# A change to a kernel

A Trainium2 kernel in Tile. Each change is traced through the code before it is run; then its result is given, and at the end why.

## The inputs

From the reference program:

~~~python
D_MODEL = 1024
BATCH = 1
SEQ = 2048
DEPTH = 1
DEC_BATCH = 1
DEC_SEQ = 64
PAST_LEN = 4096
CHUNK = 64
D_MIX = D_MODEL
D_DELTA = D_MIX // 2
D_POOL = D_MIX - D_DELTA
N_DHEADS = 4
HEAD_DIM = D_DELTA // N_DHEADS
D_QKV = 3 * D_DELTA
CONV_W = 4
POOL_WINDOWS = (2, 4, 8, 16)
N_POOL_GROUPS = len(POOL_WINDOWS)
POOL_GROUP = D_POOL // N_POOL_GROUPS
POOL_HIST = max(POOL_WINDOWS) - 1
D_IN = D_QKV + D_DELTA + 2 * N_DHEADS + D_POOL
D_FF = -(-8 * D_MODEL // (3 * 256)) * 256
EPS = 1e-6
kernel_name = "hybrid_gdn_pool_stream_step"
_drawn_inputs = setup_inputs
def setup_inputs(seed: int = 0) -> dict:
    key = jax.random.key(seed)
    ks = jax.random.split(key, 24)
    nrm = lambda k, shape, s: jax.random.normal(k, shape, jnp.float32) * s
    dt = jnp.exp(jax.random.uniform(ks[8], (DEPTH, N_DHEADS), jnp.float32, np.log(1e-3), np.log(0.1)))
    return {
        "x_prompt": nrm(ks[0], (BATCH, SEQ, D_MODEL), 1.0),
        "x_sample": nrm(ks[1], (DEC_BATCH, DEC_SEQ, D_MODEL), 1.0),
        "state_conv": nrm(ks[2], (DEPTH, DEC_BATCH, CONV_W - 1, D_QKV), 1.0),
        "state_delta": nrm(ks[3], (DEPTH, DEC_BATCH, N_DHEADS, HEAD_DIM, HEAD_DIM), 0.3),
        "state_pool": nrm(ks[4], (DEPTH, DEC_BATCH, POOL_HIST, D_POOL), 1.0),
        "norm1_w": 1.0 + nrm(ks[5], (DEPTH, D_MODEL), 0.05),
        "w_in": nrm(ks[6], (DEPTH, D_MODEL, D_IN), D_MODEL ** -0.5),
        "conv_w": nrm(ks[7], (DEPTH, CONV_W, D_QKV), CONV_W ** -0.5),
        "a_log": jnp.log(jax.random.uniform(ks[9], (DEPTH, N_DHEADS), jnp.float32, 1.0, 16.0)),
        "dt_bias": dt + jnp.log(-jnp.expm1(-dt)),
        "onorm_w": 1.0 + nrm(ks[10], (DEPTH, HEAD_DIM), 0.05),
        "pool_w": nrm(ks[11], (DEPTH, N_POOL_GROUPS, POOL_GROUP, POOL_GROUP), POOL_GROUP ** -0.5),
        "pool_scale": 1.0 + nrm(ks[12], (DEPTH, D_POOL), 0.1),
        "w_out": nrm(ks[13], (DEPTH, D_MIX, D_MODEL), D_MIX ** -0.5),
        "norm2_w": 1.0 + nrm(ks[14], (DEPTH, D_MODEL), 0.05),
        "w_gate": nrm(ks[15], (DEPTH, D_MODEL, D_FF), D_MODEL ** -0.5),
        "w_up": nrm(ks[16], (DEPTH, D_MODEL, D_FF), D_MODEL ** -0.5),
        "w_down": nrm(ks[17], (DEPTH, D_FF, D_MODEL), D_FF ** -0.5),
        "normf_w": 1.0 + nrm(ks[18], (D_MODEL,), 0.05),
    }
def setup_inputs(seed=0):
    import zlib
    import numpy as np
    out = dict(_drawn_inputs(seed))
    spreads = {}
    factors = {'onorm_w': 2.68}
    for name, (base, spread) in spreads.items():
        noise = np.random.default_rng([zlib.crc32(name.encode()), seed]).standard_normal(out[name].shape)
        drawn = base * np.exp(spread * noise) if base else spread * noise
        out[name] = __import__('jax').numpy.asarray(drawn.astype(out[name].dtype))
    for name, factor in factors.items():
        out[name] = (out[name] * factor).astype(out[name].dtype)
    return out
~~~

## The kernel

This version passes the check below. Parts that the changes do not touch are left out, as marked.

~~~python
from contextlib import ExitStack
import concourse.bass as bass
import concourse.tile as tile
from concourse import mybir
from concourse._compat import with_exitstack
F16 = mybir.dt.float16
BF16 = mybir.dt.bfloat16
F32 = mybir.dt.float32
F32R = mybir.dt.float32r
AF = mybir.ActivationFunctionType
ALU = mybir.AluOpType
PSUM = bass.MemoryType.PSUM
DRAM = bass.MemoryType.DRAM
P = 128
D = 1024
KT = D // P
SEQ = 2048
DEC = 64
NTOK = SEQ + DEC
C = 128
NF = 22
EPS = 1e-6
NH = 4
WIN = (2, 4, 8, 16)
HP = 15
PB = (512, 512, 512, 512)
NB = tuple(n + (DEC if j == 0 else 0) for j, n in enumerate(PB))
T0 = tuple(sum(NB[:j]) for j in range(len(NB)))
NBLK = len(PB)
MB = max(NB)
SO = PB[0] + 3
PSO = PB[0] + HP
NB2 = 3
TB2 = NTOK // NB2
N2 = TB2 // 2
YX = PB[0] + 3 + DEC
PX = PB[0] + 2 * HP + DEC
SUBS2 = ((0, N2), (N2, N2))
FGROUPS = (4, 4, 4, 4, 3, 3)
FW = ("11", "S2", "12", "S1", "S4", "S3", "22")
FH = ("11", "T2", "21", "T1", "22", "T3", "T4")
OUT_AFTER = 1
@with_exitstack
def hybrid_kernel(ctx, tc, a, o):
    nc = tc.nc
    act = nc.scalar.activation
    tt = nc.vector.tensor_tensor
    ts = nc.vector.tensor_scalar
    stt = nc.vector.scalar_tensor_tensor
    clock = {"pe": 0.0}
    chains = []
    def cost(n, dt):
        clock["pe"] += n * (1.67e-3 if dt == F32 else 0.427e-3) + 0.005
    def mm(out, lhsT, rhs, start, stop):
        nc.tensor.matmul(out, lhsT, rhs, start=start, stop=stop)
        n = 1
        for d in out.shape[1:]:
            n *= d
        cost(n, rhs.dtype)
    def transpose(out, in_, identity):
        nc.tensor.transpose(out, in_, identity)
        cost(out.shape[-1], F16)
    class Chain:
        def __init__(self, gen, after=0.0):
            self.gen, self.at, self.gate, self.done = gen, clock["pe"] + after, None, False
            chains.append(self)
        def step(self):
            try:
                r = next(self.gen)
            except StopIteration:
                self.done = True
                chains.remove(self)
                return
            if callable(r):
                self.gate, r = r, 0.0
            self.at = clock["pe"] + r
        def wait(self):
            drain(lambda: self.done)
        def runnable(self):
            if self.gate is not None and self.gate():
                self.gate = None
            return self.gate is None
    def pump():
        for c in list(chains):
            if c.runnable() and c.at <= clock["pe"]:
                c.step()
    def drain(until=lambda: False):
        while chains and not until():
            c = min((c for c in chains if c.runnable()), key=lambda c: c.at)
            if c.at > clock["pe"]:
                clock["lost"] = clock.get("lost", 0) + c.at - clock["pe"]
                clock["pe"] = c.at
            c.step()
    nc.scalar.preload_act_table_set("natural_log_exp_and_others")
    cpool = ctx.enter_context(tc.tile_pool(name="cpool", bufs=1))
    wpool = ctx.enter_context(tc.tile_pool(name="wpool", bufs=1))
    opool = ctx.enter_context(tc.tile_pool(name="opool", bufs=1))
    dpool = ctx.enter_context(tc.tile_pool(name="dpool", bufs=1, space=DRAM))
    pp1 = ExitStack()
    psp = pp1.enter_context(tc.tile_pool(name="psp", bufs=1, space=PSUM))
    psq = {}
    bp = ctx.enter_context(tc.tile_pool(name="bp", bufs=1))
    p1 = ExitStack()
    cp1 = p1.enter_context(tc.tile_pool(name="cp1", bufs=1))
    gp = p1.enter_context(tc.tile_pool(name="gp", bufs=1))
    x2d = dpool.tile([KT, P, NTOK], F32, tag="x2d", name="x2d")
    hpd = dpool.tile([NB2, 7, 4, P, N2], F32, tag="hpd", name="hpd")
    def psmm(name):
        if psq:
            return psg(name)
        return psp.tile([P, 512], F32, tag="mm", name=name, bufs=PSM)
    def psg(name):
        if psq:
            return psq["pool"].tile([P, 512], F32, tag="b", name=name, bufs=8)
        return psp.tile([P, 512], F32, tag="g", name=name, bufs=8 - PSM)
    x0 = [opool.tile([P, 4, NB[0]], F32, tag="op", name=f"x0_{i}", bufs=2) for i in range(2)]
    S0 = (0, NB[0] // 2), (NB[0] // 2, NB[0] // 2)
    for lo, n in S0:
        for i in range(2):
            nc.sync.dma_start(out=x0[i][:, :, lo : lo + n],
                              in_=a["xT"][4 * i : 4 * i + 4, :, lo : lo + n].rearrange("k p t -> p k t"))
    CW = a["consts"].shape[1]
    consts = cp1.tile([P, CW], F32, tag="consts", name="consts")
    ones = cpool.tile([P, P], F32, tag="ones", name="ones")
    nc.vector.memset(ones, 1.0)
    epsc = cpool.tile([P, 1], F32, tag="epsc", name="epsc")
    nc.vector.memset(epsc, EPS)
    onec = cpool.tile([P, 1], F32, tag="onec", name="onec")
    nc.vector.memset(onec, 1.0)
    qeps = cpool.tile([P, 1], F32, tag="qeps", name="qeps")
    nc.vector.memset(qeps, P * EPS * EPS)
    nw = cpool.tile([P, 3 * KT], F32, tag="nw", name="nw")
    nc.sync.dma_start(out=nw, in_=a["nw"])
    n1w, n2w, nfw = (nw[:, i * KT : (i + 1) * KT] for i in range(3))
    plan = []
    for j in range(NBLK):
        win = [("win", m) for m in range(21)]
        at = 5 + 4 * OUT_AFTER
        plan += win[:at] + ([("wout", m) for m in range(KT)] if j else []) + win[at:]
    plan += [("wout", m) for m in range(KT)] + [("wout3", 0)]
    groups, f0 = [], 0
    for G in FGROUPS:
        groups.append((f0, G))
        f0 += G
    order = []
    for b in range(NB2):
        for f in range(NF):
            order.append(("gu", b, f))
        for gi, (f0, G) in enumerate(groups):
            order.insert(order.index(("gu", b, f0 + G)) + 1 if gi < len(groups) - 2 else len(order), ("dn", b, gi))
    for op in order:
        if op[0] == "gu":
            plan.append(("gu", op[2]))
        else:
            plan += [("dn", m, *groups[op[2]]) for m in range(KT)]
    ready = []
    state = {"at": 0}
    wq = {}
    def wtiles(nm, second=False):
        pool, x = (wq["pool"], "2") if second else (wpool, "")
        at = state["at"]
        return (lambda: pool.tile([P, 512], F32, tag="wraw" + x, name=f"wr{nm}_{at}", bufs=3 if second else 4),
                lambda: pool.tile([P, 2, 512], F32R, tag="wsp" + x, name=f"ws{nm}_{at}", bufs=4))
    def wsplit(t, raw, n=512, eng=None):
        nc.scalar.copy(t[:, 0, :n], raw[:, :n])
        (eng or nc.vector).tensor_tensor(out=t[:, 1, :n], in0=raw[:, :n], in1=t[:, 0, :n].bitcast(F32), op=ALU.subtract)
    def prep():
        key = plan[state["at"]]
        state["at"] += 1
        if key[0] in ("win", "wout", "wout3"):
            parts = []
            for i in range(2):
                raw, t = (f() for f in wtiles(f"p{i}"))
                if key[0] == "wout3":
                    nc.sync.dma_start(out=raw.rearrange("p (m c) -> p m c", c=P),
                                      in_=a["wout"][4 * i : 4 * i + 4, :, 3 * P : 4 * P].rearrange("m p c -> p m c"))
                else:
                    nc.sync.dma_start(out=raw, in_=a[key[0]][key[1]][:, 512 * i : 512 * i + 512])
                wsplit(t, raw)
                parts.append(t)
        elif key[0] == "dn":
            _, m, f0, G = key
            raw, parts = (f() for f in wtiles("d", m % 2 == 0))
            nc.sync.dma_start(out=raw[:, : G * P], in_=a["wd"][m][:, f0 * P : (f0 + G) * P])
            wsplit(parts, raw, G * P, nc.gpsimd if m in DPOOL else nc.vector)
        else:
            parts = prep_strassen(key)
        ready.append((key, parts))
    def prep_strassen(key):
        q = {f"{i}{j}": a[nm][key[1]][:, (j - 1) * 512 : j * 512]
             for i, nm in ((1, "wg"), (2, "wu")) for j in (1, 2)}
        raw = {}
        for nm, src in (("11", "11"), ("S1", "21"), ("22", "22"), ("12", "12")):
            raw[nm] = wtiles(nm)[0]()
            nc.sync.dma_start(out=raw[nm], in_=q[src])
        for nm in ("S3", "S2", "S4"):
            raw[nm] = wtiles(nm, True)[0]()
        gt = nc.gpsimd.tensor_tensor
        gt(out=raw["S3"], in0=raw["11"], in1=raw["S1"], op=ALU.subtract)
        gt(out=raw["S1"], in0=raw["S1"], in1=raw["22"], op=ALU.add)
        gt(out=raw["S2"], in0=raw["S1"], in1=raw["11"], op=ALU.subtract)
        gt(out=raw["S4"], in0=raw["12"], in1=raw["S2"], op=ALU.subtract)
        t = {}
        for i, nm in enumerate(FW):
            t[nm] = wtiles(nm, i % 2 == 1)[1]()
            wsplit(t[nm], raw[nm], 512, nc.gpsimd if nm in WPOOL else nc.vector)
        return t
    def weights_ahead():
        while state["at"] < len(plan) and len(ready) < AHEAD + 1:
            if plan[state["at"]][0] in ("gu", "dn") and not wq:
                return
            prep()
    def weights(*key):
        weights_ahead()
        k, hl = ready.pop(0)
        assert k == key, (k, key)
        return hl
    def dense(ps, w, acts, lo, n, at=lambda k: (k // 4, k % 4)):
        for i, (k, t) in enumerate(acts):
            wp, c = at(k)
            ks = slice(c * P, (c + 1) * P)
            for q, (wi, ai) in enumerate(((0, 0), (0, 1), (1, 0))):
                mm(ps[:, :n], w[wp][:, wi, ks], t[:, ai, lo : lo + n],
                   start=(i == 0 and q == 0), stop=(i == len(acts) - 1 and q == 2))
            pump()
    def product(nm, w, acts):
        ps = psg(nm)[:, :N2]
        for i, t in enumerate(acts):
            ks = slice(i * P, (i + 1) * P)
            for q, (wi, ai) in enumerate(((0, 0), (0, 1), (1, 0))):
                mm(ps, w[:, wi, ks], t[:, ai, :], start=(i == 0 and q == 0), stop=(i == len(acts) - 1 and q == 2))
            pump()
        return ps
    def split(dst, sl, src):
        nc.scalar.copy(dst[:, 0, sl], src)
        tt(dst[:, 1, sl], src, dst[:, 0, sl].bitcast(F32), ALU.subtract)
    class Block:
        def __init__(self, j):
            self.j, self.t0, self.NB, self.PB = j, T0[j], NB[j], PB[j]
            self.dec = j == 0
            self.o = None
            self.nch = self.PB // C
            self.subs = S0 if self.dec else ((0, self.NB),)
            def segs(sample):
                if not self.dec:
                    return [(0, 0, self.PB, 0)]
                cut = S0[1][0]
                return [(0, 0, cut, 0), (1, 0, self.PB - cut, cut), (1, self.PB - cut, DEC, sample)]
# ... lines 249 to 251 left out
    def stream_x(src, nm, t0, width):
        def get(k, lo, n):
            t = wpool.tile([P, 512], F32, tag="xs", name=f"{nm}{k}_{t0 + lo}", bufs=4)
            nc.sync.dma_start(out=t[:, :n], in_=src[k, :, t0 + lo : t0 + lo + n])
            return t[:, :n]
        return get
    def rstd_pe(tag, r, src, subs, pool, ttag, tbufs):
        for lo, n in subs:
            rs = r[:, lo : lo + n]
            ps = psg(f"rp{tag}{lo}")
            for k in range(KT):
                sq = pool.tile([P, n], F32, tag=ttag, name=f"sq{k}{tag}{lo}", bufs=tbufs)
                act(sq[:, :n], src(k, lo, n), AF.Square)
                mm(ps[:, :n], ones, sq[:, :n], start=k == 0, stop=k == KT - 1)
            act(rs, ps[:, :n], AF.Ln, bias=epsc, scale=1.0 / D)
            act(rs, rs, AF.Exp, scale=-0.5)
            yield (lo, n)
    def rstd(tag, r, src, subs, pool, ttag, tbufs, eng):
        for lo, n in subs:
            rs = r[:, lo : lo + n]
            for k in range(KT):
                x = src(k, lo, n)
                if k == 0:
                    act(rs, x, AF.Square)
                else:
                    sq = pool.tile([P, n], F32, tag=ttag, name=f"sq{k}{tag}{lo}", bufs=tbufs)
                    act(sq[:, :n], x, AF.Square)
                    eng.tensor_tensor(out=rs, in0=rs, in1=sq[:, :n], op=ALU.add)
                yield LAT_STAT
            yield 3 * LAT_STAT
            ps = psg(f"rp{tag}{lo}")
            mm(ps[:, :n], ones, rs, start=True, stop=True)
            act(rs, ps[:, :n], AF.Ln, bias=epsc, scale=1.0 / D)
            act(rs, rs, AF.Exp, scale=-0.5)
    def run(gen):
        for _ in gen:
            pass
    from_x0 = lambda k, lo, n: x0[k // 4][:, k % 4, lo : lo + n]
    def norm_stats(B):
        B.r = cpool.tile([P, TB2], F32, tag="r", name=f"rn{B.j}")
        if B.j == 0:
            B.stats = rstd_pe("n1_0", B.r, from_x0, S0, gp, "ext", 4)
        else:
            Chain(rstd(f"n1_{B.j}", B.r, stream_x(a["xT"], "xa", B.t0, B.NB), [(0, B.NB)], gp, "ext", 4, nc.gpsimd))
    def norm_apply(B):
        hh = [bp.tile([P, 4, 2, MB], F32R, tag=f"h{i}", name=f"h{i}_{B.j}") for i in range(2)]
        B.h = [(k, hh[k // 4][:, k % 4]) for k in range(KT)]
        src = stream_x(a["xT"], "xb", B.t0, B.NB)
        for lo, n in B.stats if B.j == 0 else [(0, B.NB)]:
            for k in range(KT):
                t = from_x0(k, lo, n) if B.j == 0 else src(k, lo, n)
                stt(t, t, n1w[:, k : k + 1], B.r[:, lo : lo + n], ALU.mult, ALU.mult)
                split(B.h[k][1], slice(lo, lo + n), t)
    def project(B, m):
        w = weights("win", m)
        out = []
        for lo, n in B.subs:
            ps = psmm(f"pp{B.j}_{m}_{lo}")
            dense(ps, w, B.h, lo, n)
            out.append(ps)
        return out
    B = Block(0)
    norm_stats(B)
    norm_apply(B)
    weights_ahead()
    nc.sync.dma_start(out=consts, in_=a["consts"])
    names = {}
    at = 0
    for nm, w in CONSTS:
# ... lines 321 to 329 left out
    sphist = names["spool"].rearrange("p (m t) -> p m t", t=HP)
    Ss = names["sdelta"].rearrange("p (h v) -> p h v", v=P)
    coef = cp1.tile([64, 1], F32, tag="coef", name="coef")
    act(coef, alog, AF.Exp)
    ts(coef, coef, -1.0, None, ALU.mult)
    selp = cp1.tile([64, 4, 1], F32R, tag="selp", name="selp")
    nc.vector.tensor_copy(selp, names["sel"][:64].unsqueeze(2))
    seln = cp1.tile([64, 4, 1], F32R, tag="seln", name="seln")
    ts(seln, names["sel"][:64].unsqueeze(2), -1.0, None, ALU.mult)
    lm_f = gp.tile([P, 8, P], F32, tag="w2", name="lm_f", bufs=2)
    nc.sync.dma_start(out=lm_f, in_=a["lmask"])
    lmask = cp1.tile([P, 7, P], F16, tag="lmask", name="lmask")
    nc.vector.tensor_copy(lmask, lm_f[:, :7])
    negm = cp1.tile([P, P], BF16, tag="negm", name="negm")
    nc.vector.tensor_copy(negm, lm_f[:, 7])
    id16 = cp1.tile([P, P], F16, tag="id16", name="id16")
    nc.vector.tensor_copy(id16, ident)
    idbf = cp1.tile([P, P], BF16, tag="idbf", name="idbf")
    nc.vector.tensor_copy(idbf, ident)
    chist = cp1.tile([P, 12, 3], F32, tag="chist", name="chist")
    nc.vector.memset(chist, 0.0)
    phist = cp1.tile([P, 4, HP], F32, tag="phist", name="phist")
    nc.vector.memset(phist, 0.0)
    Sp = cp1.tile([P, NH, P], F32, tag="Sp", name="Sp")
    nc.vector.memset(Sp, 0.0)
    def bc(t, nch, n):
        return t.unsqueeze(1).to_broadcast([t.shape[0], nch, n])
    class Gdn:
        def __init__(self, tag, B, h, Yqk, Yvz, off, n, nch, c0, S, otok):
            self.tag, self.B, self.h, self.Yqk, self.Yvz = tag, B, h, Yqk, Yvz
            self.off, self.n, self.nch, self.c0, self.S, self.otok = off, n, nch, c0, S, otok
            self.small = "s" if n < C else ""
            self.prior, self.done, self.front_done = None, False, False
            self.W = n * nch
        def gt(self, shape, dt, t, bufs=1, n=""):
            return gp.tile(shape, dt, tag=t + self.small, name=f"{t}{n}_{self.tag}", bufs=2 if t == "osq" else 1 if self.small else bufs)
        def big(self, dt, t, bufs=1, n=""):
            return self.gt([P, 1, DEC] if self.small else [P, 4, C], dt, t, bufs, n)
        def three(self, ps):
            return ps[: self.n, : self.W].rearrange("p (c n) -> p c n", n=self.n)
        def front(self):
            tag, h, n, nch, off, W, c0, B = self.tag, self.h, self.n, self.nch, self.off, self.W, self.c0, self.B
            Yqk, gt, big, three = self.Yqk, self.gt, self.big, self.three
            EC, Ghl = B.EC, B.Ghl
            sl = slice(off, off + W)
            cs = slice(0, nch)
            ksq = gt([P, 2, DEC] if self.small else [P, 2, YX], F32, "w2", 2)
            act(ksq[:, 0, :W], Yqk[:, 1, sl], AF.Square)
            yield 1.5
            kn = self.kn = gt([P, 3, 4], F32, "kn", 3)
# ... lines 380 to 390 left out
            EG = big(F32, "T32", n="g")
            act(EG[:, cs], gb[:, :W].rearrange("p (c n) -> p c n", n=n), AF.Exp)
            EL = self.EL = gt([P, 4, 1], F32, "EL", 3)
# ... lines 394 to 404 left out
            U = big(F32, "Gst")
# ... lines 406 to 419 left out
            T = V = None
            nlev = n.bit_length() - 1
            for l in range(nlev):
# ... lines 423 to 448 left out
                T, V = Tn, Vn
                yield LAT_TV
            F = big(F32, "F")
# ... lines 452 to 457 left out
            X = V
            for i in range(2):
# ... lines 460 to 466 left out
                X = Xn
# ... lines 468 to 519 left out
        def all(self):
            yield from self.front()
            self.front_done = True
            if self.prior is not None:
                yield lambda: self.prior.done
            yield from self.seq()
            self.done = True
    def rows(B):
        j, YW, nch = B.j, B.YW, B.nch
        Ghl = B.Ghl = gp.tile([64, SO + P], F32R, tag="Ghl", name=f"Ghl{j}", bufs=2)
        EC = B.EC = gp.tile([P, 5, 12], F32, tag="EC", name=f"EC{j}", bufs=2)
        xr = gp.tile([64, YX], F32, tag="w2", name=f"xr{j}", bufs=2)
        er = gp.tile([64, YX], F32, tag="w2", name=f"er{j}", bufs=2)
# ... lines 533 to 541 left out
        Rt = gp.tile([96, YX], F32, tag="w2", name=f"Rt{j}", bufs=2)
        nc.gpsimd.memset(Rt[64:96], 0.0)
        ts(Rt[:64, :YW], er[:, :YW], coef, None, ALU.mult)
        chunks = [(c * C, C) for c in range(nch)] + ([(SO, DEC)] if B.dec else [])
        for lo, n in chunks:
            nc.vector.tensor_tensor_scan(Rt[0:4, lo : lo + n], ones[0:4, :n], Rt[0:4, lo : lo + n], 0.0,
                                         ALU.mult, ALU.add)
        for c, (lo, n) in enumerate(chunks):
            ts(Rt[64:68, lo : lo + n], Rt[0:4, lo : lo + n], Rt[0:4, lo + n - 1 : lo + n], -1.0,
# ... lines 551 to 555 left out
        if B.dec:
            act(EC[:DEC, nch, :], pc[:DEC, 12 * nch : 12 * nch + 12], AF.Exp)
            nc.vector.memset(Ghl.bitcast(F32), 0.0)
        nc.vector.tensor_copy(Ghl[0:32, :YW], Rt[0:32, :YW])
        tt(Ghl[32:64, :YW], Rt[0:32, :YW], Ghl[0:32, :YW].bitcast(F32), ALU.subtract)
    def head_project(B, h):
        j, YW = B.j, B.YW
        if len(heads) > 1:
            drain(lambda: all(g.done for g in heads[-2]))
        Yqk = gp.tile([P, 2, YX], F32, tag="Yqk", name=f"Yqk{j}_{h}", bufs=2)
        Yvz = gp.tile([P, 2, YX], F32, tag="Yvz", name=f"Yvz{j}_{h}", bufs=2)
        Yi = [Yqk[:, 0], Yqk[:, 1], Yvz[:, 0], Yvz[:, 1]]
        if B.dec:
            nc.gpsimd.memset(Yi[3][:, B.PB : SO], 0.0)
        for i in range(3):
            m = 4 * i + h
            ext = gp.tile([P, PX], F32, tag="ext", name=f"ext{j}_{m}", bufs=4)
            nc.gpsimd.tensor_copy(ext[:, 0:3], chist[:, m, :])
            if B.dec:
                nc.gpsimd.tensor_copy(ext[:, SO : SO + 3], schist[:, m, :])
            pp = project(B, 1 + 4 * h + i)
            for p, b, n, dst in B.segs:
                nc.scalar.copy(ext[:, 3 + dst : 3 + dst + n], pp[p][:, b : b + n])
            nc.gpsimd.tensor_copy(chist[:, m, :], ext[:, B.PB : B.PB + 3])
            if B.dec:
                nc.sync.dma_start(out=o["csamp"][m], in_=ext[:, SO + DEC : SO + DEC + 3])
            ts(Yi[i][:, :YW], ext[:, 0:YW], convw[:, m, 0:1], None, ALU.mult)
            for t in range(1, 4):
                stt(Yi[i][:, :YW], ext[:, t : t + YW], convw[:, m, t : t + 1], Yi[i][:, :YW], ALU.mult, ALU.add)
        pp = project(B, 4 + 4 * h)
        for p, b, n, dst in B.segs:
            nc.scalar.copy(Yi[3][:, dst : dst + n], pp[p][:, b : b + n])
        for nm, Yt in (("a", Yqk), ("b", Yvz)):
            E = gp.tile([P, 2, YX], F32, tag="w2", name=f"E{nm}{B.j}_{h}", bufs=2)
            act(E[:, :, :YW], Yt[:, :, :YW], AF.Exp, scale=-1.0)
            act(E[:, :, :YW], E[:, :, :YW], AF.Ln, bias=onec)
            act(E[:, :, :YW], E[:, :, :YW], AF.Exp, scale=-1.0)
            tt(Yt[:, :, :YW], Yt[:, :, :YW], E[:, :, :YW], ALU.mult)
        out = [Gdn(f"p{j}_{h}", B, h, Yqk, Yvz, 0, C, B.nch, 0, Sp, 0)]
        if B.dec:
            out.append(Gdn(f"s{j}_{h}", B, h, Yqk, Yvz, SO, DEC, 1, B.nch, Ss, B.PB))
        return out
    def pool_group(B, g, pp):
        j, PW, win = B.j, B.PW, WIN[g]
        pe = gp.tile([P, PX], F32, tag="ext", name=f"pe{j}_{g}", bufs=4)
        nc.gpsimd.tensor_copy(pe[:, 0:HP], phist[:, g, :])
        if B.dec:
            nc.gpsimd.tensor_copy(pe[:, PSO : PSO + HP], sphist[:, g, :])
        for p, b, n, dst in B.psegs:
            nc.scalar.copy(pe[:, HP + dst : HP + dst + n], pp[p][:, b : b + n])
        nc.gpsimd.tensor_copy(phist[:, g, :], pe[:, B.PB : B.PB + HP])
        if B.dec:
            nc.sync.dma_start(out=o["psamp"][g], in_=pe[:, PSO + DEC : PSO + DEC + HP])
        cur, step = pe, 1
        while step < win:
            nx = gp.tile([P, PX], F32, tag="pw", name=f"pw{j}_{g}_{step}", bufs=2)
            lo = 2 * step - 1
            nc.gpsimd.tensor_tensor(out=nx[:, lo:PW], in0=cur[:, lo:PW], in1=cur[:, lo - step : PW - step],
                                    op=ALU.add)
            cur, step = nx, 2 * step
        dd = gp.tile([P, PX], F32, tag="pw", name=f"pd{j}_{g}", bufs=2)
        stt(dd[:, HP:PW], cur[:, HP:PW], 1.0 / win, pe[:, HP:PW], ALU.mult, ALU.subtract)
        if j == 0:
            tt(dd[:, HP : HP + 16], cur[:, HP : HP + 16], pcnt[:, g, :], ALU.mult)
            tt(dd[:, HP : HP + 16], dd[:, HP : HP + 16], pe[:, HP : HP + 16], ALU.subtract)
        yield 8.0
        yield lambda: B.o is not None
        for s0, sn, dst in [(0, B.PB, 0)] + ([(B.PB, DEC, PSO)] if B.dec else []):
            ps = psg(f"pq{j}_{g}_{s0}")
            mm(ps[:, :sn], poolw[:, g, :], dd[:, HP + dst : HP + dst + sn], start=True, stop=True)
            ot = B.o[4 + g]
            act(ot[:, 0, s0 : s0 + sn], ps[:, :sn], AF.Copy, scale=psc[:, g : g + 1])
            stt(ot[:, 1, s0 : s0 + sn], ps[:, :sn], psc[:, g : g + 1],
                ot[:, 0, s0 : s0 + sn].bitcast(F32), ALU.mult, ALU.subtract)
    def new_o(B):
        four = [opool.tile([P, 4, 2, MB], F32R, tag="op", name=f"op{k}_{B.j}", bufs=2) for k in range(2)]
        B.o = [four[k // 4][:, k % 4] for k in range(KT)]
    def out_proj(B):
        src = stream_x(a["xT"], "xc", B.t0, B.NB)
        for m in range(KT):
            w = weights("wout", m)
            for lo, n in B.subs:
                x = src(m, lo, n)
                ps = psmm(f"pz{B.j}_{m}_{lo}")
                dense(ps, w, list(enumerate(B.o)), lo, n)
                tt(x, ps[:, :n], x, ALU.add)
                nc.sync.dma_start(out=x2d[m, :, B.t0 + lo : B.t0 + lo + n], in_=x)
    def stats2(b, pool, tag, tbufs):
        r = cpool.tile([P, TB2], F32, tag="r", name=f"r{b}")
        src = stream_x(x2d, f"xd{b}_", TB2 * b, TB2)
        yield from rstd(f"n2_{b}", r, src, SUBS2, pool, tag, tbufs, nc.gpsimd)
        yield 2.0
        gt = nc.gpsimd.tensor_tensor
        def put(nm, k, t):
            nc.sync.dma_start(out=hpd[b, FH.index(nm), k], in_=t)
        def get(k, i):
            t = src(k, N2 * i, N2)
            stt(t, t, n2w[:, k : k + 1], r[:, N2 * i : N2 * i + N2], ALU.mult, ALU.mult)
            return t
        def new(nm, k):
            return wpool.tile([P, 512], F32, tag="xs", name=f"x{nm}{k}_{b}", bufs=4)[:, :N2]
        for k in range(4):
            b12, b22 = get(k, 1), get(k + 4, 1)
            yield LAT_APPLY
            t3 = new("t3", k)
            gt(out=t3, in0=b22, in1=b12, op=ALU.subtract)
            put("T3", k, t3)
            b11 = get(k, 0)
            put("11", k, b11)
            yield LAT_APPLY
            gt(out=b12, in0=b12, in1=b11, op=ALU.subtract)
            put("T1", k, b12)
            put("22", k, b22)
            yield LAT_APPLY
            t2 = new("t2", k)
            gt(out=t2, in0=b22, in1=b12, op=ALU.subtract)
            put("T2", k, t2)
            b21 = get(k + 4, 0)
            put("21", k, b21)
            yield LAT_APPLY
            t4 = new("t4", k)
            gt(out=t4, in0=b21, in1=t2, op=ALU.subtract)
            put("T4", k, t4)
            yield LAT_APPLY
# ... lines 680 to 682 left out
    for j in range(NBLK):
        rows(B)
        nxt = Block(j + 1) if j + 1 < NBLK else None
        B.heads = []
        if prev is None:
            new_o(B)
        for h in range(NH):
            heads.append(head_project(B, h))
            for g in heads[-1]:
                g.prior, last[g.small] = last[g.small], g
                B.heads.append(g)
                Chain(g.all(), LAT_SILU)
            if h == OUT_AFTER and prev is not None:
                drain(lambda: all(g.done for g in prev.heads) and all(c.done for c in prev.pools))
                out_proj(prev)
                new_o(B)
            if h == 1 and nxt is not None:
                norm_stats(nxt)
            if h == 1 and nxt is None:
                stats0 = Chain(stats2(0, gp, "ext", 4))
        B.pools = []
        for g in range(4):
            pp = project(B, 17 + g)
            B.pools.append(Chain(pool_group(B, g, pp)))
        if nxt is not None:
            norm_apply(nxt)
        prev, B = B, (nxt if nxt is not None else B)
    hq = {}
    def load_h(b, names):
        for nm in names:
            for k in range(4):
                t = hq[nm][k]
                raw = wpool.tile([P, 512], F32, tag="xs", name=f"xh{nm}{k}_{b}", bufs=4)[:, :N2]
                nc.sync.dma_start(out=raw, in_=hpd[b, FH.index(nm), k])
                nc.scalar.copy(t[:, 0], raw)
                (nc.gpsimd if k in HPOOL else nc.vector).tensor_tensor(
                    out=t[:, 1], in0=raw, in1=t[:, 0].bitcast(F32), op=ALU.subtract)
                yield LAT_LOAD
    stats0.wait()
    hA = [bp.tile([P, 6, 2, N2], F32R, tag=f"h{i}", name=f"hA{i}") for i in range(2)]
    for i in range(12):
        hq.setdefault(FH[i // 4], []).append(hA[i // 6][:, i % 6])
    Chain(load_h(0, FH[:3]))
    drain(lambda: all(g.done for g in B.heads[:3]) and all(c.done for c in B.pools))
    Ya = gp.tile([P, 2, YX], F32, tag="Yqk", name="part_a", bufs=2)
    Yb = gp.tile([P, 2, YX], F32, tag="Yvz", name="part_b", bufs=2)
    part = [Ya[:, 0], Ya[:, 1], Yb[:, 0], Yb[:, 1]]
    part += [gp.tile([P, PX], F32, tag="ext", name=f"part{m}", bufs=4) for m in range(4)]
    first = [(k, B.o[k]) for k in (4, 5, 6, 7, 0, 1, 2)]
    src = stream_x(a["xT"], "xc", B.t0, B.NB)
    for m in range(KT):
        x = src(m, 0, B.NB)
        w = weights("wout", m)
        ps = psmm(f"pz{B.j}_{m}")
        dense(ps, w, first, 0, B.NB)
        tt(part[m][:, : B.NB], ps[:, : B.NB], x, ALU.add)
    drain()
    w = weights("wout3", 0)
    for m in range(KT):
        ps = psmm(f"py{B.j}_{m}")
        dense(ps, w, [(m, B.o[3])], 0, B.NB)
        tt(part[m][:, : B.NB], ps[:, : B.NB], part[m][:, : B.NB], ALU.add)
        nc.sync.dma_start(out=x2d[m, :, B.t0 : B.t0 + B.NB], in_=part[m][:, : B.NB])
    nc.sync.dma_start(out=o["cprompt"].rearrange("m p t -> p m t"), in_=chist)
    nc.sync.dma_start(out=o["pprompt"].rearrange("m p t -> p m t"), in_=phist)
    nc.sync.dma_start(out=o["dprompt"].rearrange("h k v -> k h v"), in_=Sp)
    nc.sync.dma_start(out=o["dsamp"].rearrange("h k v -> k h v"), in_=Ss)
    p1.close()
    pp1.close()
    f2 = ctx.enter_context(tc.tile_pool(name="f2", bufs=1))
    wq["pool"] = f2
    psq["pool"] = ctx.enter_context(tc.tile_pool(name="psq", bufs=1, space=PSUM))
    for nm in FH[3:]:
        t = f2.tile([P, 4, 2, N2], F32R, tag=f"h{nm}", name=f"hB{nm}")
        hq[nm] = [t[:, k] for k in range(4)]
    Chain(load_h(0, FH[3:]))
    weights_ahead()
    def new_y(b):
        ys = [f2.tile([P, 2, N2], F32, tag=f"y{m}", name=f"y{m}_{b}") for m in range(KT)]
        for m, y in enumerate(ys):
            nc.sync.dma_start(out=y, in_=x2d[m, :, b * TB2 : (b + 1) * TB2].rearrange("p (s n) -> p s n", n=N2))
        return ys
    def final_norm(b, ys):
        at = lambda k, i: ys[k][:, i]
        for i in range(2):
            rf = cpool.tile([P, TB2], F32, tag="r", name=f"rf{b}_{i}")
            src = lambda k, lo, n: at(k, i)
            if b == NB2 - 1:
                run(rstd_pe(f"nf{b}_{i}_", rf, src, [(0, N2)], f2, "t", TB))
            else:
                yield from rstd(f"nf{b}_{i}_", rf, src, [(0, N2)], f2, "t", TB, nc.gpsimd)
            for k in range(KT):
                stt(at(k, i), at(k, i), nfw[:, k : k + 1], rf[:, :N2], ALU.mult, ALU.mult)
                lo = b * TB2 + i * N2
                nc.sync.dma_start(out=o["yT"][k, :, lo : lo + N2], in_=at(k, i))
                yield LAT_STAT
    def tmp(nm):
        return f2.tile([P, N2], F32, tag="t", name=nm, bufs=TB)
    def gate_up(b, f):
        w = weights("gu", f)
        tag = f"{b}_{f}"
        ht = h3t[f % 6]
        def prod(nw, nh):
            return product(f"p{nw}_{tag}", w[nw], hq[nh])
        def sigmoid(e, x):
            act(e, x, AF.Exp, scale=-1.0)
            act(e, e, AF.Ln, bias=onec)
            act(e, e, AF.Exp, scale=-1.0)
        def finish(i, e, g, u):
            sl = slice(i * N2, (i + 1) * N2)
            tt(e, e, g, ALU.mult)
            tt(e, e, u, ALU.mult)
            split(ht, sl, e)
        p1 = prod("11", "11")
        nc.scalar.copy(g1 := tmp(f"g1_{tag}"), p1)
        p6 = prod("S2", "T2")
        tt(u2 := tmp(f"u2_{tag}"), p6, g1, ALU.add)
        p2 = prod("12", "21")
        tt(g1, p2, g1, ALU.add)
        sigmoid(e1 := tmp(f"e1_{tag}"), g1)
        p5 = prod("S1", "T1")
        tt(g2 := tmp(f"g2_{tag}"), p5, u2, ALU.add)
        p3 = prod("S4", "22")
        q = g2
        tt(g2 := tmp(f"g3_{tag}"), p3, q, ALU.add)
        sigmoid(e2 := tmp(f"e2_{tag}"), g2)
        p7 = prod("S3", "T3")
        tt(q, p7, q, ALU.add)
        tt(u2, p7, u2, ALU.add)
        finish(1, e2, g2, q)
        p4 = prod("22", "T4")
        tt(u2, p4, u2, ALU.add)
        finish(0, e1, g1, u2)
        return ht
    def down(b, gi, h3, ys):
        f0, G = groups[gi]
        for m in range(KT):
            w = weights("dn", m, f0, G)
            for i in range(2):
                ps = psmm(f"d{b}_{gi}_{m}_{i}")
                dense(ps, [w], list(enumerate(h3)), i * N2, N2, lambda k: (0, k))
                y = ys[m][:, i]
                tt(y, y, ps[:, :N2], ALU.add)
    six = [opool.tile([P, 3, 2, TB2], F32R, tag="op", name=f"h3_{i}", bufs=2) for i in range(2)]
    h3t = [six[i // 3][:, i % 3] for i in range(6)]
    h3, ys = {}, None
    for op in order:
        b = op[1]
        if op[0] == "gu":
            f = op[2]
            if f == 0:
                drain()
            if f == 1:
                ys = new_y(b)
            if f == 2 and b + 1 < NB2:
                Chain(stats2(b + 1, f2, "t", TB))
            h3[f] = gate_up(b, f)
            if f == NF - 1 and b + 1 < NB2:
                Chain(load_h(b + 1, FH))
        else:
            f0, G = groups[op[2]]
            down(b, op[2], [h3.pop(f0 + i) for i in range(G)], ys)
            if op[2] == len(groups) - 1:
                Chain(final_norm(b, ys))
    drain()
TCKW = {}
AHEAD = 3
PSM = 2
LAT_A = 1.4
LAT_D = 1.3
LAT_F = 1.5
LAT_TV = 2.0
LAT_G = 4.0
LAT_SILU = 7.0
LAT_STAT = 1.0
LAT_APPLY = 1.2
TB = 8
WQ = 3
WPOOL = ()
DPOOL = ()
HPOOL = (1, 3)
LAT_LOAD = 0.6
CONSTS = (("ident", 128), ("convw", 48), ("onw", 1), ("psc", 4), ("pcnt", 64), ("poolw", 512), ("sgn", 1),
          ("dtb", 1), ("alog", 1), ("sel12", 12), ("sel", 4), ("sconv", 36), ("spool", 60), ("sdelta", 512))
def _layout(inp):
    import numpy as np
    g = {k: np.asarray(v) for k, v in inp.items()}
    f32 = np.float32
    r = {}
    xp, xs = g["x_prompt"][0], g["x_sample"][0]
    xa = np.concatenate([xp[: PB[0]], xs, xp[PB[0] :]], axis=0)
    r["xT"] = xa.T.reshape(KT, P, NTOK)
    col = lambda w: w.reshape(-1, P).T
    r["nw"] = np.concatenate([col(g["norm1_w"][0]), col(g["norm2_w"][0]), col(g["normf_w"])], axis=1)
    w = g["w_in"][0]
    def tiles(w):
        K, M = w.shape
        return w.reshape(K // P, P, M // P, P).transpose(2, 1, 0, 3).reshape(M // P, P, K)
    ab = np.zeros((D, P), f32)
    ab[:, 0:4] = w[:, 2048:2052]
    ab[:, 32:36] = w[:, 2052:2056]
    cols = [ab]
    for h in range(NH):
        for i in range(4):
# ... lines 887 to 930 left out
_OUTS = {
    "yT": (KT, P, NTOK),
    "cprompt": (12, P, 3), "dprompt": (4, P, P), "pprompt": (4, P, HP),
    "csamp": (12, P, 3), "dsamp": (4, P, P), "psamp": (4, P, HP),
}
def kernel(**inputs):
    import numpy as np
    import concourse.bacc as bacc
    from concourse.bass_utils import run_bass_kernel_spmd as run
    nc = bacc.Bacc("TRN2", target_bir_lowering=False, num_devices=1)
    lay = _layout(inputs)
    arrays, a, o = {}, {}, {}
    for name, v in lay.items():
        arrays[f"in_{name}_dram"] = v
        a[name] = nc.dram_tensor(f"in_{name}_dram", v.shape, mybir.dt.from_np(v.dtype), kind="ExternalInput").ap()
    for name, shape in _OUTS.items():
        o[name] = nc.dram_tensor(f"out_{name}_dram", shape, F32, kind="ExternalOutput").ap()
# ... lines 948 to 952 left out
    yp = np.ascontiguousarray(np.concatenate([ya[: PB[0]], ya[PB[0] + DEC :]], axis=0))[None]
    ys = np.ascontiguousarray(ya[PB[0] : PB[0] + DEC])[None]
    rows = lambda t, n: np.ascontiguousarray(t.transpose(2, 0, 1).reshape(n, -1))[None, None]
    return (yp, ys, rows(got["cprompt"], 3), got["dprompt"][None, None], rows(got["pprompt"], HP),
            rows(got["csamp"], 3), got["dsamp"][None, None], rows(got["psamp"], HP))
~~~

## The check

Each version is built for the chip and then run in the instruction-level simulator with its race detector on. The run must end, and the outputs must be finite and agree with the reference within bounds. A version can fail by a data race, a semaphore race, a deadlock, NaN or inf, wrong values, a read of memory that it has not written, or a refusal by the build. The simulator fills memory that was never written with NaN and refuses most reads of bytes that still belong to an earlier tile. Tile gives a tile its slot at its first write; tiles of one tag take their slots in the order in which the code first writes them, while other ready work may be reordered; a deadlock over slots is found when the kernel is built.

## Change 1, to the kernel above

~~~diff
--- before.py
+++ after.py
@@ -76,6 +76,9 @@
             self.at = clock["pe"] + r
         def wait(self):
             drain(lambda: self.done)
+        def finish(self):
+            while not self.done:
+                self.step()
         def runnable(self):
             if self.gate is not None and self.gate():
                 self.gate = None
@@ -278,7 +281,7 @@
                     act(sq[:, :n], x, AF.Square)
                     eng.tensor_tensor(out=rs, in0=rs, in1=sq[:, :n], op=ALU.add)
                 yield LAT_STAT
-            yield 3 * LAT_STAT
+            yield WAIT_STAT
             ps = psg(f"rp{tag}{lo}")
             mm(ps[:, :n], ones, rs, start=True, stop=True)
             act(rs, ps[:, :n], AF.Ln, bias=epsc, scale=1.0 / D)
@@ -644,7 +647,7 @@
         r = cpool.tile([P, TB2], F32, tag="r", name=f"r{b}")
         src = stream_x(x2d, f"xd{b}_", TB2 * b, TB2)
         yield from rstd(f"n2_{b}", r, src, SUBS2, pool, tag, tbufs, nc.gpsimd)
-        yield 2.0
+        yield 4.0
         gt = nc.gpsimd.tensor_tensor
         def put(nm, k, t):
             nc.sync.dma_start(out=hpd[b, FH.index(nm), k], in_=t)
@@ -712,10 +715,13 @@
         for nm in names:
             for k in range(4):
                 t = hq[nm][k]
-                raw = wpool.tile([P, 512], F32, tag="xs", name=f"xh{nm}{k}_{b}", bufs=4)[:, :N2]
+                if "pool" in wq:
+                    raw = wq["pool"].tile([P, N2], F32, tag="t", name=f"xh{nm}{k}_{b}", bufs=TB)
+                else:
+                    raw = wpool.tile([P, 512], F32, tag="xs", name=f"xh{nm}{k}_{b}", bufs=4)[:, :N2]
                 nc.sync.dma_start(out=raw, in_=hpd[b, FH.index(nm), k])
                 nc.scalar.copy(t[:, 0], raw)
-                (nc.gpsimd if k in HPOOL else nc.vector).tensor_tensor(
+                (nc.gpsimd if b and k in HPOOL else nc.vector).tensor_tensor(
                     out=t[:, 1], in0=raw, in1=t[:, 0].bitcast(F32), op=ALU.subtract)
                 yield LAT_LOAD
     stats0.wait()
@@ -724,38 +730,40 @@
         hq.setdefault(FH[i // 4], []).append(hA[i // 6][:, i % 6])
     Chain(load_h(0, FH[:3]))
     drain(lambda: all(g.done for g in B.heads[:3]) and all(c.done for c in B.pools))
-    Ya = gp.tile([P, 2, YX], F32, tag="Yqk", name="part_a", bufs=2)
-    Yb = gp.tile([P, 2, YX], F32, tag="Yvz", name="part_b", bufs=2)
-    part = [Ya[:, 0], Ya[:, 1], Yb[:, 0], Yb[:, 1]]
-    part += [gp.tile([P, PX], F32, tag="ext", name=f"part{m}", bufs=4) for m in range(4)]
     first = [(k, B.o[k]) for k in (4, 5, 6, 7, 0, 1, 2)]
     src = stream_x(a["xT"], "xc", B.t0, B.NB)
+    at3 = slice(B.t0, B.t0 + B.NB)
     for m in range(KT):
         x = src(m, 0, B.NB)
         w = weights("wout", m)
         ps = psmm(f"pz{B.j}_{m}")
         dense(ps, w, first, 0, B.NB)
-        tt(part[m][:, : B.NB], ps[:, : B.NB], x, ALU.add)
+        tt(x, ps[:, : B.NB], x, ALU.add)
+        nc.sync.dma_start(out=x2d[m, :, at3], in_=x)
     drain()
-    w = weights("wout3", 0)
-    for m in range(KT):
-        ps = psmm(f"py{B.j}_{m}")
-        dense(ps, w, [(m, B.o[3])], 0, B.NB)
-        tt(part[m][:, : B.NB], ps[:, : B.NB], part[m][:, : B.NB], ALU.add)
-        nc.sync.dma_start(out=x2d[m, :, B.t0 : B.t0 + B.NB], in_=part[m][:, : B.NB])
-    nc.sync.dma_start(out=o["cprompt"].rearrange("m p t -> p m t"), in_=chist)
-    nc.sync.dma_start(out=o["pprompt"].rearrange("m p t -> p m t"), in_=phist)
-    nc.sync.dma_start(out=o["dprompt"].rearrange("h k v -> k h v"), in_=Sp)
-    nc.sync.dma_start(out=o["dsamp"].rearrange("h k v -> k h v"), in_=Ss)
+    for nm, t in (("cprompt", chist), ("pprompt", phist)):
+        nc.sync.dma_start(out=o[nm].rearrange("m p t -> p m t"), in_=t)
+    for nm, t in (("dprompt", Sp), ("dsamp", Ss)):
+        nc.sync.dma_start(out=o[nm].rearrange("h k v -> k h v"), in_=t)
     p1.close()
     pp1.close()
+    src = stream_x(x2d, "xd", B.t0, B.NB)
+    def last_out():
+        w = weights("wout3", 0)
+        for m in range(KT):
+            x = src(m, 0, B.NB)
+            ps = psmm(f"py{B.j}_{m}")
+            dense(ps, w, [(m, B.o[3])], 0, B.NB)
+            tt(x, ps[:, : B.NB], x, ALU.add)
+            nc.sync.dma_start(out=x2d[m, :, at3], in_=x)
     f2 = ctx.enter_context(tc.tile_pool(name="f2", bufs=1))
     wq["pool"] = f2
     psq["pool"] = ctx.enter_context(tc.tile_pool(name="psq", bufs=1, space=PSUM))
     for nm in FH[3:]:
         t = f2.tile([P, 4, 2, N2], F32R, tag=f"h{nm}", name=f"hB{nm}")
         hq[nm] = [t[:, k] for k in range(4)]
-    Chain(load_h(0, FH[3:]))
+    fill = Chain(load_h(0, FH[3:]))
+    last_out()
     weights_ahead()
     def new_y(b):
         ys = [f2.tile([P, 2, N2], F32, tag=f"y{m}", name=f"y{m}_{b}") for m in range(KT)]
@@ -825,25 +833,32 @@
                 tt(y, y, ps[:, :N2], ALU.add)
     six = [opool.tile([P, 3, 2, TB2], F32R, tag="op", name=f"h3_{i}", bufs=2) for i in range(2)]
     h3t = [six[i // 3][:, i % 3] for i in range(6)]
-    h3, ys = {}, None
+    h3, ys = {}, {}
+    def between(b):
+        if b >= 0:
+            yield from final_norm(b, ys.pop(b))
+        ys[b + 1] = new_y(b + 1)
+        if b + 2 < NB2:
+            yield from stats2(b + 2, f2, "t", TB)
     for op in order:
         b = op[1]
         if op[0] == "gu":
             f = op[2]
             if f == 0:
-                drain()
-            if f == 1:
-                ys = new_y(b)
-            if f == 2 and b + 1 < NB2:
-                Chain(stats2(b + 1, f2, "t", TB))
+                fill.finish()
+            if op == ("gu", 0, 2):
+                nxt = Chain(between(-1))
             h3[f] = gate_up(b, f)
             if f == NF - 1 and b + 1 < NB2:
-                Chain(load_h(b + 1, FH))
+                nxt.finish()
+                fill = Chain(load_h(b + 1, FH))
         else:
             f0, G = groups[op[2]]
-            down(b, op[2], [h3.pop(f0 + i) for i in range(G)], ys)
+            while b not in ys:
+                nxt.step()
+            down(b, op[2], [h3.pop(f0 + i) for i in range(G)], ys[b])
             if op[2] == len(groups) - 1:
-                Chain(final_norm(b, ys))
+                nxt = Chain(between(b) if b + 1 < NB2 else final_norm(b, ys[b]))
     drain()
 TCKW = {}
 AHEAD = 3
@@ -862,6 +877,7 @@
 DPOOL = ()
 HPOOL = (1, 3)
 LAT_LOAD = 0.6
+WAIT_STAT = 8.0
 CONSTS = (("ident", 128), ("convw", 48), ("onw", 1), ("psc", 4), ("pcnt", 64), ("poolw", 512), ("sgn", 1),
           ("dtb", 1), ("alog", 1), ("sel12", 12), ("sel", 4), ("sconv", 36), ("spool", 60), ("sdelta", 512))
 def _layout(inp):
~~~

### Trace

1. The diff, in order.
- `Chain.finish` steps one chain until `done`, with no look at the gate or clock.
- `rstd` yields `WAIT_STAT` (8.0) in place of 3.0 before its PSUM tile; `stats2` yields 4.0 in place of 2.0.
- `load_h` takes `raw` from f2 tag `t` ([P, 352], 8 slots) once `wq` holds the pool, else from `xs`; block 0 subtracts on VectorE only.
- The last out-projection drops `part`: the first pass adds into `x` (`xs`) and stores to `x2d`. `last_out` reloads it, adds the o[3] term and stores again, after p1/pp1 close and f2/psq open.
- The state outputs are issued by two loops.
- `ys` becomes a dict. `between(b)` chains final_norm(b), new_y(b+1) and stats2(b+2). The `drain()` at f == 0 becomes `fill.finish()`, and `nxt.finish()` and `while b not in ys: nxt.step()` are added.
- `WAIT_STAT = 8.0` is a module global.

2. Can the longer `WAIT_STAT` let `norm_apply(nxt)` be traced before Ln/Exp write `B.r`? Nothing waits on that chain. It starts at h == 1 and needs 8 × 1.0 + 8.0 = 16 of clock. One project on a later block is 8 × 3 matmuls of 512 columns: 24 × (0.2186 + 0.005) = 5.4. Between h == 1 and `norm_apply` lie heads 2 and 3 (8 projects) and 4 pool projects, 12 × 5.4 = 64, and `pump()` runs after every k. The chain ends well before; this closes by count. Its stats tile holds no `ext` slot across the longer yield, since `sq` is written and added before the `yield`.

3. First pass of the last out-projection. `x = src(m, 0, 512)` fills an `xs` tile. Meanwhile `load_h(0, FH[:3])` is pumped inside `dense`; "pool" is not yet in `wq`, so it takes `xs` too. Live at once: x plus one raw that is not held across a yield, 2 of 4 slots. `tt(x, ps, x)` has one PSUM input and is on VectorE. The following `drain()` completes that chain and head 3, so `B.o[3]` is fully written, and no chain straddles the pool change.

4. `last_out` reads `x2d[m, :, 1600:2112]`. Who writes it? The first pass wrote exactly `at3` for each m. `x2d` is a dpool tile, so the read after write and the write after read on the second store are tracked; the Trainium skill (DMA page) says queue order alone would not do, and a completion wait is what Tile's tracked edges give. `psmm` sees `psq` set and uses tag `b`, so no closed PSUM pool is touched. `src` was built with `stream_x`, whose tiles come from wpool, still open. `dense(ps, w, [(m, B.o[3])], ...)` has one act, start at q == 0 and stop at q == 2. The column `(m//4, m%4)` matches wout3's layout.

5. Does `weights("wout3", 0)` after `wq` is set deadlock? `ready` holds wout3 already, since the `AHEAD + 1` entries reach it during the last wout calls and `weights_ahead` then stops at gu. It now preps gu0, gu1, gu2 before the pop. Tag `wsp` has 4 slots: wout3 takes 2, gu0's "11" and "12" take 2, and gu0's S4 and 22 wait for wout3's matmuls. Those matmuls need `xs`, a `b` bank and o[3], none held by the blocked preps. gu0's raws fill `wraw` (4) after wout3's two raws are freed by their own splits. All waits point to earlier weights in order, so there is no cycle. gu1 waits behind gu0's products in the same manner.

6. Fill for block 0: `fill = Chain(load_h(0, FH[3:]))` steps during `last_out` and is completed by `fill.finish()` at f == 0, before gate_up reads `hq`. FH[:3] was completed by the drain. `hpd[0]` was written by `stats0`, waited on. `raw` is [P, 352], all written by the DMA. The subtract on VectorE has SBUF operands only.

7. Tag `t`, 8 slots. gate_up holds g1, u2, e1, g2, g3, e2: at most 6. Of tag `t`, chains pumped inside `product` take only the sq of `rstd`, not held across its yield, so the live count at any allocation is at most 7. Tag `xs`: in `stats2` b12, b22, t3, b11 make 4; t3's slot frees at its `put` before t2 needs one, and b12 frees for t4. The fill no longer uses `xs` there, and `last_out` has ended. Nothing exceeds the slots.

8. Tag `r`, one slot. between(-1): stats2(1). between(0): rf0_0, rf0_1, then r2. between(1): rf1_0, rf1_1. Last: rf2_0, rf2_1. Each is sequential in one generator. Can two generators overlap? between(0) starts after `nxt.finish()` at (gu,0,21) ended between(-1). The final one starts after between(1), which ends in the very step that sets ys[2], as `b + 2 < NB2` is 4th-block false (3 < 3). No overlap.

9. The `ys` order. (gu,0,2) makes between(-1); its first step runs new_y(0). The first dn of block 0 comes after (gu,0,4), and the `while` forces the step otherwise. After down(0,5), between(0) pops ys[0], normalises, stores, then new_y(1) reuses the `y{m}` slots (one each) once the stores release them. Before dn(1,0) the loop steps until 1 is in ys. Block 2 is the same with between(1). `step` on a finished chain would raise at `chains.remove`, but a finished `between` has set its key, and `finish` tests `done`.

10. Without the drain, is `hpd[b+1]` written before load? At (gu,b,21) `nxt.finish()` completes stats2(b+1), then the load chain starts. For b = 0 nxt is between(-1), with stats2(1); for b = 1 it is between(0), with stats2(2). The load overwrites `hq` only after gate_up(b,21) has been traced, and dn groups 4 and 5 read h3t, not hq. stats2(2) reads x2d 1408..2111, whose last store is traced in `last_out`. new_y(2) is later still.

11. h3t: block b+1's f = 0 writes slot 0 after both trailing downs of b popped theirs. `six` reuses opool's `op` slots after `last_out`, the last reader of `B.o`. PSUM tag `b`: a product tile plus a stats tile, far below 8. No generator calls `pump`, so `finish` and `step` do not re-enter a running one. Closes.

12. Left-out lines (front, seq, rows, parts of the layout) are not altered by the diff. The riskiest new access is `last_out` reading and rewriting `x2d[:, :, 1600:2112]`, closed by the tracked DRAM tile and by its trace position before `between`. Next is tracing without the drain, closed by `fill.finish()` and `nxt.finish()`. The forecast is that the version should pass.

Verdict before the run: it passes the check (chance of passing: 90 in 100).

### Result

The version passed the check.

## Why change 1 passed

A near version deadlocked:

~~~text
DeadlockException: Deadlock detected!
Tile y0_1_17646 (needed by I-17654, InstDMACopy from kernel.py::767) is waiting for a slot of tag 'y0' of pool 'f2' (bufs=1); all of that tag's slots are held by y0_0_12408.
Tile y1_1_17647 (needed by I-17655, InstDMACopy from kernel.py::767) is waiting for a slot of tag 'y1' of pool 'f2' (bufs=1); all of that tag's slots are held by y1_0_12409.
Tile y2_1_17648 (needed by I-17656, InstDMACopy from kernel.py::767) is waiting for a slot of tag 'y2' of pool 'f2' (bufs=1); all of that tag's slots are held by y2_0_12410.
[cut]
~~~

From that version to this one (the hunks that bear on the fault; 7 others are left out):

~~~diff
--- before.py
+++ after.py
@@ -830,5 +834,11 @@
     six = [opool.tile([P, 3, 2, TB2], F32R, tag="op", name=f"h3_{i}", bufs=2) for i in range(2)]
     h3t = [six[i // 3][:, i % 3] for i in range(6)]
-    h3, ys = {}, None
+    h3, ys = {}, {}
+    def between(b):
+        if b >= 0:
+            yield from final_norm(b, ys.pop(b))
+        ys[b + 1] = new_y(b + 1)
+        if b + 2 < NB2:
+            yield from stats2(b + 2, f2, "t", TB)
     for op in order:
         b = op[1]
@@ -837,16 +847,17 @@
             if f == 0:
                 fill.finish()
-            if f == 1:
-                ys = new_y(b)
-            if f == 2 and b + 1 < NB2:
-                Chain(stats2(b + 1, f2, "t", TB))
+            if op == ("gu", 0, 2):
+                nxt = Chain(between(-1))
             h3[f] = gate_up(b, f)
             if f == NF - 1 and b + 1 < NB2:
+                nxt.finish()
                 fill = Chain(load_h(b + 1, FH))
         else:
             f0, G = groups[op[2]]
-            down(b, op[2], [h3.pop(f0 + i) for i in range(G)], ys)
+            while b not in ys:
+                nxt.step()
+            down(b, op[2], [h3.pop(f0 + i) for i in range(G)], ys[b])
             if op[2] == len(groups) - 1:
-                Chain(final_norm(b, ys))
+                nxt = Chain(between(b) if b + 1 < NB2 else final_norm(b, ys[b]))
     drain()
 TCKW = {}
~~~

One weak point is the `y{m}` tags in `f2`: `new_y` allocates without a `bufs` argument from a pool with `bufs=1`, so each has one slot, and the change removes the `drain()` at `f == 0`. In `between`, `yield from final_norm(b, ys.pop(b))` precedes `ys[b + 1] = new_y(b + 1)`. Every read and store of the old y tiles is therefore traced before the DMA that first writes the new ones. `while b not in ys: nxt.step()` forces this before `down`.

The near version had the other order, and it also started stats2 at `f == 2` beside final_norm, both on the one-slot tag `r`. It started `Chain(final_norm(b, ys))`, had only `fill.finish()` at `f == 0`, and called `ys = new_y(b)` at `f == 1`. By the code's clock, one `gate_up` costs 7 × 12 matmuls × 0.1553, about 13.0. The final norm's yields add up to 2 × (8 + 3 + 8) = 38 with the old wait of `3 * LAT_STAT`, or 2 × (8 + 8 + 8) = 48 with `WAIT_STAT`; the near version's line is not printed, and either sum is well above 13. So y0_1 was requested while later uses of y0_0 were still untraced. The message fits this: y0_1, needed by an `InstDMACopy`, waits for tag `y0` (bufs=1), held by y0_0. That the later uses were untraced is read from the code.

The rule, from the message and Tile's release after all accessors, is that a one-slot tile's last use must not wait for its successor's first write or for work behind that write; here tracing the last use before that write secures this. The kernel before change 1 had the `f == 1` line too, and its `drain()` at `f == 0` protected it.

On a chip. No chip run of this version is shown, and a pass in the simulator leaves that open.

The trace in hindsight. The forecast was right. Step 8 decided it: final_norm and stats2 run one after the other in one generator, so their tiles on the one-slot tag `r` do not overlap, where in the near version they could. Steps 9 and 10 support it: `between(0)` runs as normalise, store, then `new_y(1)` on the one-slot `y{m}` tags, and `nxt.finish()` ends one generator before the next needs tag `r` or `hpd`. The pass settles, for the build and simulator, the wsp/wraw order of step 5, the `xs` and `t` counts of step 7 and the reload of `x2d` in step 4. The closing step ranks the `x2d` rewrite as riskiest, while the near run's message names the y slots. Step 12 only notes that left-out lines are unchanged, and no verdict rests on them.

To carry over. When a full drain between blocks is replaced by generators stepped on a modelled clock, check for each one-slot tag that every use of the old tile is traced before the new tile's first write.
